# A change to a kernel

A Trainium2 kernel in Tile. Each change is traced through the code before it is run; then its result is given, and at the end why.

## The inputs

From the reference program:

~~~python
D_MODEL = 1024
BATCH = 1
SEQ = 256
DEPTH = 2
CHUNK = 64
N_MIXERS = 2
N_CONV_LAYERS = (DEPTH + 1) // 2
N_RET_LAYERS = DEPTH // 2
CONV_WIDTH = 31
RET_HEADS = 4
RET_QK_DIM = D_MODEL
RET_V_DIM = 2 * D_MODEL
RET_HEAD_QK = RET_QK_DIM // RET_HEADS
RET_HEAD_V = RET_V_DIM // RET_HEADS
ROPE_BASE = 10000.0
N_GROUPS = 4
EXPERTS_PER_GROUP = 8
N_EXPERTS = N_GROUPS * EXPERTS_PER_GROUP
TOP_K_IN_GROUP = 2
EXPERT_FF = D_MODEL // 2
DEEPNORM_ALPHA = (2.0 * DEPTH) ** 0.25
DEEPNORM_BETA = (8.0 * DEPTH) ** -0.25
LN_EPS = 1e-5
kernel_name = "hybrid_conv_retention_hmoe_deepnorm"
_drawn_inputs = setup_inputs
def setup_inputs(seed: int = 0) -> dict:
    key = jax.random.key(seed)
    ks = jax.random.split(key, 26)
    D, F = D_MODEL, EXPERT_FF
    nrm = jax.random.normal
    f32 = jnp.float32
    x = nrm(ks[0], (BATCH, SEQ, D), f32)
    offset = jax.random.randint(ks[1], (BATCH, 1), 0, 4096, dtype=jnp.int32)
    positions = (offset + jnp.arange(SEQ, dtype=jnp.int32)[None, :]).astype(jnp.int32)
    Lc, Lr = N_CONV_LAYERS, N_RET_LAYERS
    return {
        "x": x,
        "positions": positions,
        "conv_w_pw1": nrm(ks[2], (Lc, D, 2 * D), f32) * D ** -0.5,
        "conv_b_pw1": nrm(ks[3], (Lc, 2 * D), f32) * 0.02,
        "conv_w_dw": nrm(ks[4], (Lc, CONV_WIDTH, D), f32) * CONV_WIDTH ** -0.5,
        "conv_b_dw": nrm(ks[5], (Lc, D), f32) * 0.02,
        "conv_ln_g": 1.0 + 0.05 * nrm(ks[6], (Lc, D), f32),
        "conv_ln_b": nrm(ks[7], (Lc, D), f32) * 0.02,
        "conv_w_pw2": nrm(ks[8], (Lc, D, D), f32) * D ** -0.5 * DEEPNORM_BETA,
        "conv_b_pw2": nrm(ks[9], (Lc, D), f32) * 0.02,
        "ret_w_qkvg": nrm(ks[10], (Lr, D, 2 * RET_QK_DIM + 2 * RET_V_DIM), f32) * D ** -0.5,
        "ret_gn_g": 1.0 + 0.05 * nrm(ks[11], (Lr, RET_V_DIM), f32),
        "ret_gn_b": nrm(ks[12], (Lr, RET_V_DIM), f32) * 0.02,
        "ret_w_o": nrm(ks[13], (Lr, RET_V_DIM, D), f32) * RET_V_DIM ** -0.5 * DEEPNORM_BETA,
        "ln1_g": 1.0 + 0.05 * nrm(ks[14], (DEPTH, D), f32),
        "ln1_b": nrm(ks[15], (DEPTH, D), f32) * 0.02,
        "ln2_g": 1.0 + 0.05 * nrm(ks[16], (DEPTH, D), f32),
        "ln2_b": nrm(ks[17], (DEPTH, D), f32) * 0.02,
        "moe_w_grp": nrm(ks[18], (DEPTH, D, N_GROUPS), f32) * D ** -0.5,
        "moe_b_grp": nrm(ks[19], (DEPTH, N_GROUPS), f32) * 0.01,
        "moe_w_route": nrm(ks[20], (DEPTH, D, N_EXPERTS), f32) * D ** -0.5,
        "moe_b_route": nrm(ks[21], (DEPTH, N_EXPERTS), f32) * 0.01,
        "moe_w_gate": nrm(ks[22], (DEPTH, N_EXPERTS, D, F), f32) * D ** -0.5,
        "moe_w_up": nrm(ks[23], (DEPTH, N_EXPERTS, D, F), f32) * D ** -0.5,
        "moe_w_down": nrm(ks[24], (DEPTH, N_EXPERTS, F, D), f32) * F ** -0.5 * DEEPNORM_BETA,
    }
def setup_inputs(seed=0):
    import zlib
    import numpy as np
    out = dict(_drawn_inputs(seed))
    spreads = {}
    factors = {'conv_b_pw1': 5.773,
     'conv_b_dw': 4.317,
     'conv_ln_g': 3.234,
     'conv_ln_b': 6.319,
     'conv_b_pw2': 3.246,
     'ret_gn_g': 4.44,
     'ret_gn_b': 8.0,
     'moe_b_grp': 8.0,
     'moe_b_route': 6.7}
    for name, (base, spread) in spreads.items():
        noise = np.random.default_rng([zlib.crc32(name.encode()), seed]).standard_normal(out[name].shape)
        drawn = base * np.exp(spread * noise) if base else spread * noise
        out[name] = __import__('jax').numpy.asarray(drawn.astype(out[name].dtype))
    for name, factor in factors.items():
        out[name] = (out[name] * factor).astype(out[name].dtype)
    return out
~~~

## The kernel

This version passes the check below. Parts that the changes do not touch are left out, as marked.

~~~python
import math
from collections import deque
from contextlib import ExitStack
import concourse.bass as bass
import concourse.tile as tile
from concourse import mybir
from concourse.masks import make_identity
from concourse._compat import with_exitstack
F32 = mybir.dt.float32
F32R = mybir.dt.float32r
BF = mybir.dt.bfloat16
I32 = mybir.dt.int32
AF = mybir.ActivationFunctionType
OP = mybir.AluOpType
AX = mybir.AxisListType
P = 128
D = 1024
T = 256
KT = 8
DEPTH = 2
NE = 32
FF = 512
CAP = 64
CW = 31
NH = 4
VD = 2048
ALPHA = (2.0 * DEPTH) ** 0.25
EPS = 1e-5
RING = 12
OVER_AT = 22
T4 = 9
SPLIT = 4
PAIRED = 14
WARM = [11, 8, 8, 0, 2, 0, 2, 3]
YB = 2
TAPS_PE = [2, 2, 2, 2, 2, 2, 2, 14]
TAPS_POOL = [11, 12, 11, 8, 12, 11, 12, 7]
NCC = 262
GT = 5
DG = 2
RW = 2 * DEPTH * KT
GATED_AT = 12
DKN = 384
class Weights:
    def __init__(self, nc, ringp, splitp, pieces):
        self.nc, self.ringp, self.splitp, self.pieces = nc, ringp, splitp, pieces
        self.loaded = 0
        self.tiles, self.parts = {}, {}
        self.order = [2 * i + j for i, (_, sp) in enumerate(pieces) if sp for j in range(2)]
        self.nsplit = 0
        self.nused = 0
        self.at = 0
        self.between = []
        self.stop = len(pieces)
    def load(self, n=1):
        for _ in range(n):
            if self.loaded == len(self.pieces):
                return
            src = self.pieces[self.loaded][0]
            t = self.ringp.tile([P, 2048], F32, tag="ring", name=f"w{self.loaded}")
            if isinstance(src, list):
                v = t.rearrange("p (g a b) -> p g a b", g=2, b=P)
                for g in range(2):
                    self.nc.sync.dma_start(v[:, g], src[g])
                    if self.between:
                        self.between.pop(0)()
            else:
                v = t.rearrange("p (a b) -> p a b", a=src.shape[1])
                self.nc.sync.dma_start(v, src)
            self.tiles[self.loaded] = v
            self.loaded += 1
    def ahead(self, n, pool=False):
        while self.nsplit - self.nused < n and self.nsplit < len(self.order):
            u = self.order[self.nsplit]
            i, j = divmod(u, 2)
            if i >= min(self.loaded, self.stop):
                return
            w = self.tiles[i][:, 2 * j:2 * j + 2]
            hi = self.splitp.tile([P, 2, 512], F32R, tag="hi", name=f"h{u}")
            lo = self.splitp.tile([P, 2, 512], F32R, tag="lo", name=f"l{u}")
            self.nc.scalar.activation(hi, w, AF.Copy)
            (self.nc.gpsimd if pool else self.nc.vector).tensor_tensor(lo, w, hi.bitcast(F32), op=OP.subtract)
            self.parts[u] = (hi, lo)
            self.nsplit += 1
            if j:
                self.tiles.pop(i)
                self.load()
    def half(self):
        u = self.order[self.nused]
        self.nused += 1
        self.at = u // 2 + 1
        return self.parts.pop(u)
    def take(self):
        i = self.at
        self.at += 1
        return self.tiles.pop(i)
def col_pieces(w, cols, rows, split):
    v = w.rearrange("(k p) f -> p k f", p=P)
    return [(v[:, 4 * r:4 * r + 4, 512 * c:512 * c + 512], split) for c, r in zip(cols, rows)]
@with_exitstack
def trunk(ctx, tc, a, out):
    nc = tc.nc
    ET = mybir.EngineType
    V, S, G, PE = nc.vector, nc.scalar, nc.gpsimd, nc.tensor
    ctx.enter_context(tc.manual_schedule(engines={ET.PE, ET.Activation, ET.DVE, ET.Pool}))
    consts = ctx.enter_context(tc.tile_pool(name="consts", bufs=1))
    ringp = ctx.enter_context(tc.tile_pool(name="ring", bufs=RING))
    splitp = ctx.enter_context(tc.tile_pool(name="split", bufs=SPLIT))
    small = ctx.enter_context(tc.tile_pool(name="small", bufs=2))
    handp = ctx.enter_context(tc.tile_pool(name="hand", bufs=4))
    psum = ctx.enter_context(tc.tile_pool(name="psum", bufs=2, space=bass.MemoryType.PSUM))
    def acc1(name):
        return psum.tile([P, 512], F32, tag="acc", name=name, bufs=4)
    def hand(name, dt):
        return handp.tile([P, 4, T], dt, tag="hd", name=name)
    def sm1(name, dt=F32):
        return psum.tile([P, 512], dt, tag="sm", name=name, bufs=4)
    pieces = []
    pw1 = a["conv_w_pw1"][0].rearrange("(k p) f -> p k f", p=P)
    for c in range(KT):
        pieces.append(([pw1[:, :, g * D + c * P:g * D + c * P + P] for g in (1, 0)], False))
    pieces += col_pieces(a["conv_w_pw2"][0], [0, 1, 0, 1], [0, 0, 1, 1], True)
    plan = {}
    def planned(e, q, *steps):
        plan.setdefault((e, q), []).extend(steps)
    for p in range(NE // 2):
        e, both = 2 * p + 2, (2 * p, 2 * p + 1)
        planned(e - 1, 0, ("turn", e - 2))
        if p < PAIRED:
# ... lines 130 to 132 left out
            if p < PAIRED - 1:
                planned(e + 1, 0, ("down", both, 2))
                planned(e + 1, 1, ("down", both, 3), ("parts", p))
                planned(e + 2, 0, ("scatter", p))
            else:
                planned(e, 3, ("down", both, 2), ("down", both, 3))
                planned(e + 1, 0, ("parts", p))
                planned(e + 1, 2, ("scatter", p))
        else:
            if both[1] < NE - 1:
                planned(e, 0, ("turn", e - 1))
            for x in both:
                if x < NE - 2:
                    planned(x + 1, 1, ("down", (x,), 0))
                    planned(x + 1, 2, ("down", (x,), 1))
                    planned(x + 1, 3, ("down", (x,), 2))
                    planned(*((x + 2, 0) if x % 2 == 0 else (x + 1, 3)), ("down", (x,), 3))
    planned(NE - 2, 3, ("begin", 0))
    planned(NE - 1, 0, ("parts", NE // 2 - 2))
    planned(NE - 1, 2, *[("down", (NE - 2,), k) for k in (0, 1)])
    planned(NE - 1, 3, ("scatter", NE // 2 - 2), *[("down", (NE - 2,), k) for k in (2, 3)])
    planned(NE, 0, *[("down", (NE - 1,), k) for k in range(4)])
    def moe_pieces(L):
        wg = a["moe_w_gate"][L].rearrange("e (p k) f -> e p k f", k=KT)
        wu = a["moe_w_up"][L].rearrange("e (p k) f -> e p k f", k=KT)
        wd = a["moe_w_down"][L].rearrange("e (p k) f -> e p k f", k=4)
        o = []
        for e in range(NE + 1):
            for q in range(4):
                if e < NE:
                    o.append(((wg, wu)[q % 2][e, :, q // 2 * 4:q // 2 * 4 + 4, :], True))
                for step in plan.get((e, q), ()):
                    if step[0] == "down" and step[2] % 2 == 0:
                        o += [(wd[x, :, step[2]:step[2] + 2, :], False) for x in step[1]]
        return o
    pieces += moe_pieces(0)
    ends = [len(pieces)]
    pieces += col_pieces(a["ret_w_qkvg"][0], [c for c in range(12) for _ in range(2)], [0, 1] * 12, True)
    pieces += col_pieces(a["ret_w_o"][0], [0, 1] * 4, [0, 0, 1, 1, 2, 2, 3, 3], True)
    pieces += moe_pieces(1)
    ends.append(len(pieces))
    W = Weights(nc, ringp, splitp, pieces)
    cur = consts.tile([P, 2, D], F32, name="cur")
    cstk = ExitStack()
    cp = cstk.enter_context(tc.tile_pool(name="conv", bufs=1))
    pt = cp.tile([P, KT, 36], F32, name="pt")
    S.dma_start(pt, a["conv_par"])
    xT = cp.tile([P, KT, T], F32, tag="xTt", name="xT")
    def load_x(q):
        nc.sync.dma_start(xT[:, 4 * q:4 * q + 4], a["xT"][:, 4 * q:4 * q + 4])
    load_x(0)
    W.between.append(lambda: load_x(1))
    W.load(3)
    for tt in range(2):
        nc.sync.dma_start(cur[:, tt], a["x"][0, tt * P:(tt + 1) * P, :])
    cc = consts.tile([P, NCC], F32, name="cc")
    nc.sync.dma_start(cc, a["cc"])
    wrt = consts.tile([P, DEPTH, KT, 36], F32, name="wrt")
    nc.sync.dma_start(wrt, a["router_w"])
    lnr = consts.tile([RW, P], F32, name="lnr")
    nc.sync.dma_start(lnr, a["ln2_rows"])
    brt = consts.tile([1, DEPTH, 36], F32, name="brt")
# ... lines 195 to 197 left out
    slot = cc[:, 257:258]
# ... lines 199 to 201 left out
    onesb = consts.tile([P, P], BF, name="onesb")
    V.memset(onesb, 1.0)
    def warm(n, after=None):
        if not n:
            return
        ps = sm1("warm").rearrange("p (a b) -> p a b", a=4)
        if after is not None:
            PE.matmul(ps[:, 0, 0:1], onesf, after[:, 0:1], start=True, stop=True)
        for _ in range(n):
            PE.matmul(ps, onesb, onesb[:, None, :].to_broadcast([P, 4, P]), start=True, stop=True)
    warm(WARM[0])
    ident = consts.tile([P, P], F32, name="ident")
    make_identity(nc, ident)
    identb = consts.tile([P, P], BF, name="identb")
    G.tensor_copy(identb, ident)
    onesf = consts.tile([P, P], F32, name="onesf")
    G.memset(onesf, 1.0)
    epsc = consts.tile([P, 1], F32, name="epsc")
    G.memset(epsc, EPS)
    hpi = consts.tile([P, 1], F32, name="hpi")
    G.memset(hpi, math.pi / 2)
    triub = consts.tile([P, P], BF, name="triub")
    cosT = consts.tile([P, T], F32, name="cosT")
    sinT = consts.tile([P, T], F32, name="sinT")
    def cut(t):
        return [t[:, n:n + 512] for n in range(0, t.shape[1], 512)]
    def row_bcast(src, n):
        return bass.AP(tensor=src.tensor, offset=src.offset, ap=[[0, P], [1, n]])
    def spread_rows(L, o):
        for n in range(4):
            ps = sm1(f"row{L}{n}")
            for k in range(4):
                q = L * 2 * KT + n * 4 + k
                PE.matmul(ps[:, k * P:(k + 1) * P], ident[:RW, q:q + 1].to_broadcast([RW, P]), lnr, start=True, stop=True)
            S.activation(o[:, n * 512:(n + 1) * 512], ps, AF.Copy)
    def layer_stats(tt, halves, name):
        st = small.tile([P, 2, 6], F32, tag="bst", name=name + "st")
        for n in range(2):
            V.bn_stats(st[:, n], halves[n])
        mv = small.tile([P, 2], F32, tag="mv", name=name + "mv")
        V.bn_aggr(mv, st)
        std = small.tile([P, 1], F32, tag="std", name=name + "sd")
        S.activation(std, mv[:, 1:2], AF.Sqrt, bias=epsc)
        return mv, std
    def layer_norm(tt, halves, g, b, st):
        mv, std = st
        r = small.tile([P, 1], F32, tag="rst", name=f"r{tt}")
        for n in range(2):
            hs = slice(n * 512, (n + 1) * 512)
            V.scalar_tensor_tensor(cur[:, tt, hs], halves[n], mv[:, 0:1], g[n], op0=OP.subtract, op1=OP.mult)
            if n == 0:
                V.reciprocal(r, std)
        for n in range(2):
            hs = slice(n * 512, (n + 1) * 512)
            V.scalar_tensor_tensor(cur[:, tt, hs], cur[:, tt, hs], r, b[n], op0=OP.mult, op1=OP.add)
    def preload(f):
        t = small.tile([P, 1], F32, tag="pre", name="pre")
        S.activation(t, epsc, f)
    def transposes(tt, evac):
        v = cur[:, tt].rearrange("t (k p) -> t k p", p=P)
        for q in range(2):
            ps = sm1(f"tr{tt}{q}").rearrange("p (a b) -> p a b", a=4)
            for k in range(4):
                PE.transpose(ps[:, k], v[:, q * 4 + k], ident)
            evac(ps, tt, q)
# ... lines 267 to 276 left out
        def top(v, bits):
            m, ex = math.frexp(v)
            return math.ldexp(math.floor(m * 2.0 ** bits) / 2.0 ** bits, ex)
# ... lines 280 to 286 left out
        def rnd(o, i, m):
            G.tensor_scalar(o, i, m, None, op0=OP.add)
            G.tensor_scalar(o, o, m, None, op0=OP.subtract)
        def sub(part, c):
            G.tensor_scalar(tmp, part, c, None, op0=OP.mult)
            G.tensor_tensor(ang, ang, tmp, op=OP.subtract)
# ... lines 293 to 309 left out
        def finish():
            S.activation(sinT, ang, AF.Sin)
            S.activation(tmp, ang, AF.Abs)
            S.activation(cosT, tmp, AF.Sin, bias=hpi, scale=-1.0)
        return finish
    mark = {}
    def conv(front):
# ... lines 317 to 320 left out
        h = cp.tile([P, KT, T + CW - 1], F32, tag="h", name="h")
        G.memset(h[:, :, 0:CW - 1], 0.0)
        cv = cp.tile([P, KT, T], F32, name="cv")
        shift = cp.tile([P, T], F32, name="shift")
        dgs, sums, gps, ws, sqs, pws = {}, {}, {}, {}, {}, {}
        stat = sm1("stat")
        def taps(c):
            a, b = TAPS_PE[c], TAPS_PE[c] + TAPS_POOL[c]
            return range(a), range(a, b), range(b, CW)
        def tap(c, k):
            return h[:, c, k:k + T], pt[:, c, k:k + 1]
        def diags(c):
            n = TAPS_PE[c]
            dgs[c] = cp.tile([P, n, P], F32, tag=f"dg{n}", bufs=DG if n < 6 else 1, name=f"dg{c}")
            for k in range(n):
                if c < 4 or c == KT - 1:
                    V.tensor_scalar(dgs[c][:, k], ident, pt[:, c, k:k + 1], None, op0=OP.mult)
                else:
                    S.activation(dgs[c][:, k], ident, AF.Copy, scale=pt[:, c, k:k + 1])
        def pointwise(c):
            w = W.take()
            ps = sm1(f"pw1_{c}").rearrange("p (a b) -> p a b", a=2)
            for g in range(2):
                for kt in range(KT):
                    PE.matmul(ps[:, 1 - g], w[:, g, kt], xT[:, kt], start=kt == 0, stop=kt == KT - 1)
                    if g == 0 and kt == 5 and c:
                        pe_taps(c - 1)
            W.load()
            pws[c] = ps
        def sigmoid(c):
            sg = cp.tile([P, T], F32, tag="sg", name=f"sg{c}", bufs=2)
            S.activation(sg, pws[c][:, 1], AF.Sigmoid, bias=pt[:, c, 35:36])
            return sg
        def gated(c, sg):
            ps = pws.pop(c)
            V.scalar_tensor_tensor(h[:, c, CW - 1:], ps[:, 0], pt[:, c, 34:35], sg, op0=OP.add, op1=OP.mult)
        def pe_taps(c):
            sums[c] = (acc1(f"dwa{c}"), acc1(f"dwb{c}"))
            n = TAPS_PE[c]
            for k in range(n):
                PE.matmul(sums[c][0][:, :T], dgs[c][:, k], tap(c, k)[0], start=k == 0, stop=k == n - 1,
                          skip_group_check=True)
        def side_taps(c, lo, hi):
            for k in list(taps(c)[1])[lo:hi]:
                src, wk = tap(c, k)
                if c not in gps:
                    gps[c] = cp.tile([P, T], F32, tag="gp", name=f"gp{c}", bufs=2)
                    S.activation(gps[c], src, AF.Identity, bias=pt[:, c, 31:32], scale=wk)
                else:
                    t = cp.tile([P, T], F32, tag="gt", name=f"gt{c}_{k}", bufs=GT)
                    S.activation(t, src, AF.Copy, scale=wk)
                    G.tensor_tensor(gps[c], gps[c], t, op=OP.add)
        def main_taps(c, lo, hi):
            for i, k in list(enumerate(taps(c)[2]))[lo:hi]:
                src, wk = tap(c, k)
                o = sums[c][1 if i < 2 else 1 - i % 2][:, :T]
                if i:
                    V.scalar_tensor_tensor(o, src, wk, o, op0=OP.mult, op1=OP.add)
                elif c > 1:
                    V.scalar_tensor_tensor(o, src, wk, shift, op0=OP.mult, op1=OP.add)
                else:
                    V.tensor_scalar(o, src, wk, None, op0=OP.mult)
        def merge(c, part):
            V.tensor_tensor(cv[:, c], sums[c][1 - part][:, :T], cv[:, c] if part else gps[c], op=OP.add)
        def square(c):
            sqs[c] = cp.tile([P, T], F32, tag="sq", name=f"sq{c}", bufs=2)
            S.activation(sqs[c], cv[:, c], AF.Square)
        def stats(c):
            for tt in range(2):
                for i, src in enumerate((cv[:, c], sqs[c])):
                    at = tt * 2 + i
                    PE.matmul(stat[:, at:at + 1], src[:, tt * P:(tt + 1) * P], onesf[:, 0:1],
                              start=c == 0 and at == 0, stop=c == KT - 1, skip_group_check=True)
        def residual(tt):
            for n in range(2):
                PE.matmul(accs[tt][n], ident, cur[:, tt, n * 512:(n + 1) * 512], start=True, stop=False)
# ... lines 397 to 436 left out
        W.ahead(4, pool=True)
# ... lines 438 to 446 left out
        st = small.tile([P, 2, 2], F32, tag="cst", name="cst")
        V.tensor_scalar(st, stat[:, 0:4].rearrange("p (a b) -> p a b", a=2), 1.0 / D, None, op0=OP.mult)
        var = small.tile([P, 2, 2], F32, tag="cst", name="cvar")
# ... lines 450 to 456 left out
        dg = cp.tile([P, n, P], F32, tag=f"dg{n}", name="dgs")[:, 0:4].rearrange("p (i t) c -> p i t c", i=2)
        rows = sm1("rows").rearrange("p (i t) -> p i t", i=2)
        for i in (1, 0):
            for tt in range(2):
                V.tensor_scalar(dg[:, i, tt], ident, st[:, tt, i:i + 1], None, op0=OP.mult)
                PE.matmul(rows[:, i, tt * P:(tt + 1) * P], onesf, dg[:, i, tt], start=True, stop=True)
        mr = cp.tile([P, T], F32, tag="sg", name="mr", bufs=2)
        S.activation(mr, rows[:, 0], AF.Copy)
        residual(1)
        sh = cp.tile([P, KT, T], F32R, tag="xTt", name="sh")
        sl = cp.tile([P, KT, T + CW - 1], F32R, tag="h", name="sl")[:, :, 0:T]
        def split(c):
            S.activation(sh[:, c], cv[:, c], AF.Copy)
            V.tensor_tensor(sl[:, c], cv[:, c], sh[:, c].bitcast(F32), op=OP.subtract)
        def scaled(c):
            V.tensor_tensor(cv[:, c], cv[:, c], rows[:, 1], op=OP.mult)
            (V if c < 2 else G).tensor_tensor(cv[:, c], cv[:, c], mr, op=OP.add)
        for c in range(3):
            scaled(c)
# ... lines 476 to 479 left out
            if c:
                split(c - 1)
        split(KT - 1)
        project(lambda kt: sh[:, kt], lambda kt: sl[:, kt], 2, accs)
        norms(accs, cut(lg), cut(lb), "lnc", front)
        cstk.close()
    def norms(accs, lg, lb, name, front, ahead=2):
        preload(AF.Sqrt)
        st = [layer_stats(0, accs[0], f"{name}0")]
        warm(WARM[3], st[0][0])
        W.ahead(ahead, pool=True)
        layer_norm(0, accs[0], lg, lb, st[0])
        front(0)
        st.append(layer_stats(1, accs[1], f"{name}1"))
        warm(WARM[4], st[1][0])
        W.ahead(3, pool=True)
        layer_norm(1, accs[1], lg, lb, st[1])
        front(1)
        W.ahead(4)
    def halves(tt):
        return [cur[:, tt, n * 512:(n + 1) * 512] for n in range(2)]
    def project(sh, sl, nk, accs, before=None, fresh=None):
        def mm(w, kq, j, n, tts, ks):
            hi, lo = w
            for tt in tts:
                ts = slice(tt * P, (tt + 1) * P)
                o = accs[tt][n]
                for k in ks:
                    kt = kq * 4 + j * 2 + k
                    l = kt == nk * 4 - 1
                    PE.matmul(o, sh(kt)[:, ts], hi[:, k], start=tt == fresh and kt == 0, stop=False)
                    PE.matmul(o, sh(kt)[:, ts], lo[:, k], start=False, stop=False)
                    PE.matmul(o, sl(kt)[:, ts], hi[:, k], start=False, stop=l)
        both = range(2)
        for kq in range(nk):
            if before:
                before(kq)
            if kq == 0:
                w = [[W.half() for j in both] for n in both]
                for n in both:
                    mm(w[n][0], kq, 0, n, both, [0])
                mm(w[0][0], kq, 0, 0, both, [1])
                W.ahead(1)
                mm(w[0][1], kq, 1, 0, both, both)
                W.ahead(2)
                mm(w[1][0], kq, 0, 1, both, [1])
                W.ahead(3)
                mm(w[1][1], kq, 1, 1, both, both)
                W.ahead(4)
            elif kq < nk - 1:
                for n in both:
                    for j in both:
                        mm(W.half(), kq, j, n, both, both)
                        W.ahead(4)
            else:
                w = [[W.half() for j in both] for n in both]
                for tt in both:
                    for n in both:
                        for j in both:
                            mm(w[n][j], kq, j, n, [tt], both)
    def ret_front():
        x = [[hand(f"x{p}{q}", F32R) for q in range(2)] for p in "hl"]
        ps0 = {}
        def low(ps, tt, q):
            ts = slice(tt * P, (tt + 1) * P)
            V.tensor_tensor(x[1][q][:, :, ts], ps, x[0][q][:, :, ts].bitcast(F32), op=OP.subtract)
        def evac(ps, tt, q):
            S.activation(x[0][q][:, :, tt * P:(tt + 1) * P], ps, AF.Copy)
            if tt == 0:
                ps0[q] = ps
            else:
                low(ps0[q], 0, q)
                low(ps, tt, q)
        def front(tt):
            transposes(tt, evac)
        mark["x"] = x
        return front
    def retention(front):
        x = mark["x"]
        def xh(kt):
            return x[0][kt // 4][:, kt % 4]
        def xl(kt):
            return x[1][kt // 4][:, kt % 4]
        with tc.tile_pool(name="ret", bufs=1) as rp:
            for tt in range(2):
                G.tensor_scalar(cur[:, tt], cur[:, tt], ALPHA, None, op0=OP.mult)
            def t4(name, dt=F32):
                return rp.tile([P, 2, 512], dt, tag="t4", bufs=T4, name=name)
            qk = [t4(f"qk{h}").rearrange("p a (b t) -> p (a b) t", t=T) for h in range(NH)]
            dms, gns, vv, gg, yh, yl = {}, {}, {}, {}, {}, {}
            def load_head(h):
                dms[h] = rp.tile([P, DKN], F32, tag="dm", name=f"dm{h}")
                nc.sync.dma_start(dms[h], a["decay"][h])
            def load_gn(h):
                gns[h] = rp.tile([P, 2, 512], F32, tag="gn", name=f"gn{h}")
                hs = slice(h * 512, (h + 1) * 512)
                nc.sync.dma_start(gns[h][:, 0], row_bcast(a["ret_gn_g"][0, hs], 512))
                nc.sync.dma_start(gns[h][:, 1], row_bcast(a["ret_gn_b"][0, hs], 512))
            def qk_chunk(c):
                ps = [acc1(f"qk{c}{i}").rearrange("p (b t) -> p b t", b=2) for i in range(2)]
                for j in range(4):
                    hi, lo = W.half()
                    for k in range(2):
                        kt = j * 2 + k
                        for ct in range(4):
                            cs = slice(ct * P, (ct + 1) * P)
                            o = ps[ct // 2][:, ct % 2]
                            PE.matmul(o, hi[:, k, cs], xh(kt), start=kt == 0 and ct % 2 == 0, stop=False,
                                      skip_group_check=True)
                            PE.matmul(o, hi[:, k, cs], xl(kt), start=False, stop=False, skip_group_check=True)
                            PE.matmul(o, lo[:, k, cs], xh(kt), start=False, stop=kt == KT - 1, skip_group_check=True)
                    W.ahead(4)
                for i in range(2):
                    v, o = ps[i], qk[(c % 2) * 2 + i][:, c // 2 * 2:c // 2 * 2 + 2]
                    t1 = rp.tile([P, 2, T], F32, tag="on", bufs=2, name=f"ro{c}{i}")
                    V.tensor_tensor(o, v, cosT[:, None, :].to_broadcast([P, 2, T]), op=OP.mult)
                    V.tensor_tensor(t1, v, sinT[:, None, :].to_broadcast([P, 2, T]), op=OP.mult)
                    G.tensor_tensor(o[:, 0], o[:, 0], t1[:, 1], op=OP.subtract)
                    G.tensor_tensor(o[:, 1], o[:, 1], t1[:, 0], op=OP.add)
            def vg_half(ps, half):
                for j in range(2):
                    hi, lo = W.half()
                    for k in range(2):
                        kt = half * 4 + j * 2 + k
                        for tt in range(2):
                            ts = slice(tt * P, (tt + 1) * P)
                            PE.matmul(ps[tt], xh(kt)[:, ts], hi[:, k], start=kt == 0, stop=False)
                            PE.matmul(ps[tt], xh(kt)[:, ts], lo[:, k], start=False, stop=False)
                            PE.matmul(ps[tt], xl(kt)[:, ts], hi[:, k], start=False, stop=kt == KT - 1)
                    W.ahead(4)
            def scores(h):
                p = rp.tile([P, DKN], F32, tag="pT", name=f"pT{h}")
                ps = sm1(f"sc{h}")
                for jt in range(2):
                    js = slice(jt * P, (jt + 1) * P)
                    o = ps[:, 0:T] if jt == 0 else ps[:, T:T + P]
                    for d2 in range(2):
                        PE.matmul(o, qk[h][:, 2 + d2, js], qk[h][:, d2, jt * P:T], start=d2 == 0, stop=d2 == 1)
                V.tensor_tensor(p, ps[:, :DKN], dms[h], op=OP.mult)
                if h + 1 < NH:
                    load_head(h + 1)
                return p
            def attend(h, p):
                gg[h] = t4(f"gg{h}")
                for it in range(2):
                    po = sm1(f"o{h}{it}")
                    PE.matmul(po, p[:, it * P:(it + 1) * P], vv[h][:, 0], start=True, stop=it == 0)
                    if it:
                        PE.matmul(po, p[:, T:T + P], vv[h][:, 1], start=False, stop=True)
                    st = small.tile([P, 6], F32, tag="ost", name=f"ost{h}{it}")
                    V.bn_stats(st, po)
                    mv = small.tile([P, 2], F32, tag="mv", name=f"omv{h}{it}")
                    V.bn_aggr(mv, st)
                    std = small.tile([P, 1], F32, tag="std", name=f"osd{h}{it}")
# ... lines 634 to 636 left out
                    r = small.tile([P, 1], F32, tag="rst", name=f"or{h}{it}")
# ... lines 638 to 641 left out
            def gate(h, ps):
                for tt in range(2):
                    sg = rp.tile([P, 512], F32, tag="on", bufs=2, name=f"sg{h}{tt}")
                    S.activation(sg, ps[tt], AF.Silu)
                    V.tensor_tensor(gg[h][:, tt], gg[h][:, tt], sg, op=OP.mult)
            def y_tiles(h):
                yh[h], yl[h] = [t4(f"y{p}{h}", F32R).rearrange("p a (b t) -> p (a b) t", t=T) for p in "hl"]
                for tt in range(2):
                    ps = sm1(f"yt{h}{tt}").rearrange("p (a b) -> p a b", a=4)
                    for k in range(4):
                        PE.transpose(ps[:, k], gg[h][:, tt, k * P:(k + 1) * P], ident)
                    ts = slice(tt * P, (tt + 1) * P)
                    S.activation(yh[h][:, :, ts], ps, AF.Copy)
                    V.tensor_tensor(yl[h][:, :, ts], ps, yh[h][:, :, ts].bitcast(F32), op=OP.subtract)
            load_head(0)
            load_gn(0)
            for c in range(4):
                qk_chunk(c)
            p = {}
            for c in range(4, 12):
                ps = [acc1(f"vg{c}{tt}") for tt in range(2)]
                vg_half(ps, 0)
                if 0 <= c - 6 < NH:
                    attend(c - 6, p.pop(c - 6))
                if 0 <= c - 5 < NH:
                    p[c - 5] = scores(c - 5)
                if c >= 10:
                    y_tiles(c - 10)
                vg_half(ps, 1)
                if c < 8:
                    vv[c - 4] = t4(f"vv{c - 4}")
                    for tt in range(2):
                        S.activation(vv[c - 4][:, tt], ps[tt], AF.Copy)
                else:
                    gate(c - 8, ps)
            lg, lb = [hand(f"ln1{n}", F32).rearrange("p a t -> p (a t)") for n in "gb"]
            nc.sync.dma_start(lg, row_bcast(a["ln1_g"][1], D))
            nc.sync.dma_start(lb, row_bcast(a["ln1_b"][1], D))
            accs = [[acc1(f"wo_{tt}{n}") for n in range(2)] for tt in range(2)]
            for n in range(2):
                PE.matmul(accs[1][n], ident, cur[:, 1, n * 512:(n + 1) * 512], start=True, stop=False)
            def before(kq):
                if kq in (1, 2):
                    y_tiles(kq + 1)
            project(lambda kt: yh[kt // 4][:, kt % 4], lambda kt: yl[kt // 4][:, kt % 4], NH, accs, before, fresh=0)
            rows = halves(0)
            for n in range(2):
                V.tensor_tensor(rows[n], accs[0][n], rows[n], op=OP.add)
            norms([rows, accs[1]], cut(lg), cut(lb), "lnr", front)
    def moe_front(L):
        xT = []
        def evac(ps, tt, q):
            o = xT[q][:, :, tt * P:(tt + 1) * P]
            if tt and q:
                V.tensor_copy(o, ps)
            else:
                S.activation(o, ps, AF.Copy)
        def front(tt):
            if tt == 0:
                xT.extend(hand(f"xr{L}{q}", F32) for q in range(2))
                mark["lg"] = sm1("lg")[:, 0:72].rearrange("p (a b) -> p a b", a=2)
            lgp = mark["lg"]
            PE.matmul(lgp[:, tt], onesf[0:1, :], brt[0:1, L], start=True, stop=False, skip_group_check=True)
            transposes(tt, evac)
            ts = slice(tt * P, (tt + 1) * P)
            for kt in range(KT):
                PE.matmul(lgp[:, tt], xT[kt // 4][:, kt % 4, ts], wrt[:, L, kt], start=False, stop=kt == KT - 1,
                          skip_group_check=True)
        return front
    def moe(L, next_front):
        lgp = mark["lg"]
        with tc.tile_pool(name=f"moe{L}", bufs=1) as mp:
            x1h = mp.tile([P, 2, KT, P], F32R, name="x1h")
            x1l = mp.tile([P, 2, KT, P], F32R, name="x1l")
            comb = mp.tile([P, 2, NE], F32, name="comb")
            posm = mp.tile([P, 2, NE], F32, name="posm")
            posT = mp.tile([NE, T], BF, name="posT")
            flag = mp.tile([1, 1], I32, name="flag")
            with tc.tile_pool(name=f"exp{L}", bufs=1) as ep:
                for tt in range(2):
                    v = cur[:, tt].rearrange("t (p k) -> t p k", k=KT)
                    hv = x1h[:, tt].rearrange("t k p -> t p k")
                    lv = x1l[:, tt].rearrange("t k p -> t p k")
                    S.activation(hv, v, AF.Copy)
                    G.tensor_tensor(lv, v, hv.bitcast(F32), op=OP.subtract)
                route(L, ep, lgp, comb, posm, posT, flag)
                fin = experts(L, ep, x1h, x1l, comb, posm, posT, flag)
                norms([fin[0], fin[1]], *mark["ln2"], f"lnm{L}", next_front(), 4)
    def route(L, ep, lg, comb, posm, posT, flag):
        space = ep.tile([P, 1024], F32, tag="gl", name=f"route{L}")
        used = [0]
        def words(n):
            used[0] += n
            return space[:, used[0] - n:used[0]]
        def t2(n):
            t = words(2 * n)
            return t.rearrange("p (a b) -> p a b", a=2) if n > 1 else t
        def t2b():
            return words(NE).bitcast(BF).rearrange("p (a b) -> p a b", a=2)
        def bc(x, n):
            return x[:, :, None].to_broadcast([P, 2, n])
        def first_max(x, n, is_first=OP.is_equal):
            m = t2(1)
            V.tensor_reduce(m, x, op=OP.max, axis=AX.X)
            warm(WARM[6], m)
            eq = t2(n)
            V.tensor_tensor(eq, x, bc(m, n), op=OP.is_equal)
            V.scalar_tensor_tensor(eq, eq, -64.0, iota[:, None, :n].to_broadcast([P, 2, n]), op0=OP.mult, op1=OP.add)
            f = t2(1)
            V.tensor_reduce(f, eq, op=OP.min, axis=AX.X)
            warm(WARM[7], f)
            V.tensor_tensor(eq, eq, bc(f, n), op=is_first)
            return m, eq
# ... lines 755 to 769 left out
        pp = sm1("pos")[:, 0:64].rearrange("p (a b) -> p a b", a=2)
        PE.matmul(pp[:, 0], triub, mb[:, 0], start=True, stop=True)
        PE.matmul(pp[:, 1], onesb, mb[:, 0], start=True, stop=False)
        PE.matmul(pp[:, 1], triub, mb[:, 1], start=False, stop=True)
        V.tensor_tensor(m2, m2, m1, op=OP.subtract)
        ex = t2(1)
        S.activation(ex, m2, AF.Exp)
        V.scalar_tensor_tensor(posm, pp, 1.0, mask, op0=OP.add, op1=OP.mult)
        def rest():
            pg = t2(1)
# ... lines 780 to 785 left out
            V.tensor_tensor(oh2, oh2, bc(ex, 32), op=OP.mult)
            V.tensor_tensor(comb, oh1, oh2, op=OP.add)
            posb = t2b()
            V.tensor_copy(posb, posm)
            over = t2b()
            V.tensor_scalar(over, posm, CAP + 1.0, None, op0=OP.is_ge)
            def turned():
                pt = sm1("posT", BF)
                for tt in range(2):
                    PE.transpose(pt[:NE, tt * P:(tt + 1) * P], posb[:, tt], identb)
                fp = sm1("flag")
                PE.matmul(fp[:1, 0:64], onesb[:, 0:1], over.rearrange("p a b -> p (a b)"), start=True, stop=True)
                V.tensor_copy(posT, pt[:NE, :T])
                ff = words(1)[:1]
                V.tensor_reduce(ff, fp[:1, 0:64], op=OP.add, axis=AX.X)
                V.tensor_copy(flag, ff)
            return turned
        mark["rest"] = rest
    def experts(L, ep, x1h, x1l, comb, posm, posT, flag):
        xg, gsl, gls, hs, s0, ys, ohs, gus, wds = {}, {}, {}, {}, {}, {}, {}, {}, {}
        def one_hots(pr):
            o = ep.tile([P, 2, 2, CAP], F32R, tag="oh", name=f"oh{pr}", bufs=2)
            V.tensor_tensor(o, iota1[:, None, None, :CAP].to_broadcast([P, 2, 2, CAP]),
                            posm[:, :, 2 * pr:2 * pr + 2, None].to_broadcast([P, 2, 2, CAP]), op=OP.is_equal)
            ohs[pr] = o
        def gather(pr, qs=range(4)):
            o = ohs[pr]
            if 0 in qs:
                xg[pr] = ep.tile([P, KT, 2, 2 * CAP], F32R, tag="xg", name=f"xg{pr}", bufs=2)
            x = xg[pr]
            for q in qs:
                ps = sm1(f"gp{pr}{q}").rearrange("p (k e h c) -> p k e h c", k=2, e=2, h=2)
                for k in range(2):
                    for h, src in enumerate((x1h, x1l)):
                        for tt in range(2):
                            PE.matmul(ps[:, k, :, h], src[:, tt, q * 2 + k], o[:, tt], start=tt == 0, stop=tt == 1)
                S.activation(x[:, q * 2:q * 2 + 2], ps.rearrange("p k e h c -> p k e (h c)"), AF.Copy)
        def gate_up(e, i):
            j, m = divmod(i, 2)
            if i == 0:
                gus[e] = [acc1(f"gu{e}{m}") for m in range(2)]
            for b in range(2):
                hi, lo = W.half()
                for k in range(2):
                    kt = j * 4 + b * 2 + k
                    l = xg[e // 2][:, kt, e % 2]
                    PE.matmul(gus[e][m], l, hi[:, k], start=kt == 0, stop=False)
                    PE.matmul(gus[e][m], l, lo[:, k], start=False, stop=kt == KT - 1)
                if i < 3 or b == 0:
                    W.ahead(4)
        def hidden(e, m):
            if m == 0:
                gls[e] = ep.tile([CAP, 2, 512], F32, tag="gl", name=f"gl{e}")
            gl = gls[e]
            S.activation(gl[:, m], gus[e][m][CAP:P], AF.Copy)
            V.tensor_tensor(gl[:, m], gus[e][m][0:CAP], gl[:, m], op=OP.add)
            if m == 0:
                return
            gus.pop(e)
            S.activation(gl[:, 0], gl[:, 0], AF.Silu)
            hs[e] = ep.tile([CAP, 4, P], F32, tag="h", name=f"h{e}")
            V.tensor_tensor(hs[e].rearrange("s k p -> s p k"), gl[:, 0].rearrange("s (p k) -> s p k", k=4),
                            gl[:, 1].rearrange("s (p k) -> s p k", k=4), op=OP.mult)
            W.ahead(4)
        def turn(e):
            h = hs[e]
            ps = sm1(f"hT{e}")
            p = ps[:, 0:256].rearrange("p (k c) -> p k c", k=4)
            for k in range(4):
                PE.transpose(p[:, k], h[:, k], ident[:CAP, :CAP])
            if e % 2 == 0:
                pr, gp = e // 2, ps[:, 256:258]
                for tt in range(2):
                    PE.matmul(gp, ohs[pr][:, tt].rearrange("p j c -> p (j c)").bitcast(F32), comb[:, tt, e:e + 2],
                              start=tt == 0, stop=tt == 1)
            hs[e] = ep.tile([P, 4, CAP], F32, tag="h32", name=f"h32{e}", bufs=3)
            S.activation(hs[e], p, AF.Copy)
            if e % 2 == 0:
                gsl[pr] = ep.tile([P, 1], F32, tag="gsl", name=f"gsl{pr}", bufs=2)
                for j in range(2):
                    js = slice(j * CAP, (j + 1) * CAP)
                    V.tensor_copy(gsl[pr][js], gp[js, j:j + 1])
# ... lines 868 to 881 left out
        def places(pr):
            sp = sm1(f"sp{pr}")
            for j in range(2):
                e = 2 * pr + j
                PE.matmul(sp[j * CAP:(j + 1) * CAP, :T], identb[:NE, e:e + 1].to_broadcast([NE, CAP]), posT,
                          start=True, stop=True)
            s0[pr] = ep.tile([P, T], F32R, tag="s0", name=f"s0{pr}", bufs=2)
            V.tensor_scalar(s0[pr], sp[:, :T], slot, None, op0=OP.is_equal)
        def parts(pr):
            g = gsl[pr]
            yh, yl = [hand(f"y{p}{pr}", F32R).rearrange("p a t -> p (a t)").rearrange("p (n c) -> p n c", n=2) for p in "hl"]
            for n in range(2):
                S.activation(yh[:, n], ys[pr][n], AF.Copy, scale=g)
                V.scalar_tensor_tensor(yl[:, n], ys[pr][n], g, yh[:, n].bitcast(F32), op0=OP.mult, op1=OP.subtract)
            ys[pr] = (yh, yl)
        def scatter(pr, on=None):
            for tt in range(2):
                for n in range(2):
                    held = on and tt in on
                    ps = on[tt][n] if held else sm1(f"sc{pr}{tt}{n}")
                    for i in range(2):
                        PE.matmul(ps, s0[pr][:, tt * P:(tt + 1) * P], ys[pr][i][:, n], start=not held and i == 0,
                                  stop=i == 1 and (pr == NE // 2 - 1 or not held))
                    if not held:
                        o = halves(tt)[n]
                        V.tensor_tensor(o, ps, o, op=OP.add)
        def begin(tt):
            fin[tt] = [sm1(f"fin{tt}{n}") for n in range(2)]
            for n in range(2):
                PE.matmul(fin[tt][n], ident, halves(tt)[n], start=True, stop=False)
        def run(e, q):
            for what, *step in plan.get((e, q), ()):
                if what == "down":
                    down(*step)
                elif what == "turn":
                    turn(*step)
                elif what == "begin":
                    begin(*step)
                elif what == "parts":
                    places(*step)
                    parts(*step)
                else:
                    scatter(*step, fin)
        fin = {}
        W.stop = ends[L]
        one_hots(0)
        warm(WARM[5])
        gather(0, range(2))
        turned = mark["rest"]()
        one_hots(1)
        for e in range(NE):
            p = e // 2
            if e == OVER_AT:
                rv = nc.values_load(flag[0:1, 0:1], min_val=0, max_val=T * NE)
                big = ep.tile([P, 2048], F32, tag="xg", name="ovx", bufs=2)
                mid = [ep.tile([P, 1024], F32, tag="gl", name="ovgl")[:CAP], hand("ovy", F32).rearrange("p a t -> p (a t)")[:CAP]]
                row = ep.tile([P, T], F32, tag="s0", name="ovs", bufs=2)
                pair = [acc1(f"ov{n}") for n in range(2)]
                with tc.If(rv > 0):
                    overflow(L, x1h, x1l, comb, posm, big, mid, row, pair)
            for q in range(4):
                gate_up(e, q)
                if e == 0 and q == 0:
                    turned()
                    for tt in range(2):
                        G.tensor_scalar(cur[:, tt], cur[:, tt], ALPHA, None, op0=OP.mult)
                if q == 0 and e % 2 == 0 and 0 < e < NE - 2:
                    one_hots(p + 1)
                if e == 0 and q == 1:
                    gather(0, range(2, 4))
                if q > 1:
                    hidden(e, q - 2)
                run(e, q)
                if e == NE - 2 and q == 0:
                    rows = ep.tile([P, 2048], F32, tag="xg", name=f"rows{L}", bufs=2)
                    spread_rows(L, rows)
            if e % 2 == 0 and e + 2 < NE:
                gather(p + 1)
            if L == 0 and e == 0:
                mark["rot"] = rotary_tables()
            if L == 0 and e == 4:
                mark["rot"]()
        p = NE // 2 - 1
        places(p)
        turn(NE - 1)
        run(NE, 0)
        begin(1)
        parts(p)
        scatter(p, fin)
        rows = cut(rows)
        mark["ln2"] = rows[0:2], rows[2:4]
        W.stop = len(pieces)
        return fin
    def overflow(L, x1h, x1l, comb, posm, big, mid, row, pair):
        wg = a["moe_w_gate"][L].rearrange("e (p k) f -> e p k f", k=KT)
        wu = a["moe_w_up"][L].rearrange("e (p k) f -> e p k f", k=KT)
        wd = a["moe_w_down"][L].rearrange("e (p k) f -> e p k f", k=4)
        x32 = [x1h.bitcast(F32), x1l.bitcast(F32)]
        with tc.For_i(0, NE) as e:
            es = bass.ds(e, 1)
            pe, ce = big[:, 1920:1922], big[:, 1922:1924]
            nc.vector.tensor_copy(pe, posm[:, :, es].rearrange("p a b -> p (a b)"))
            nc.vector.tensor_copy(ce, comb[:, :, es].rearrange("p a b -> p (a b)"))
            for r in range(1, T // CAP):
                o = big[:, 1536:1664].rearrange("p (a c) -> p a c", a=2)
                nc.vector.tensor_tensor(o, iota1[:, None, r * CAP:(r + 1) * CAP].to_broadcast([P, 2, CAP]),
                                        pe[:, :, None].to_broadcast([P, 2, CAP]), op=OP.is_equal)
                xg = big[:, 0:512].rearrange("p (k c) -> p k c", k=KT)
                ps = sm1(f"og{r}").rearrange("p (k c) -> p k c", k=KT)
                for kt in range(KT):
                    for i in range(4):
                        nc.tensor.matmul(ps[:, kt], x32[i // 2][:, i % 2, kt], o[:, i % 2], start=i == 0, stop=i == 3)
                nc.vector.tensor_copy(xg, ps)
                gp = sm1(f"ogs{r}")
                for tt in range(2):
# ... lines 997 to 1004 left out
                gu = pair
                for m, wsrc in enumerate((wg, wu)):
                    for kt in range(KT):
                        w = big[:, 512 + kt % 2 * 512:1024 + kt % 2 * 512]
                        nc.sync.dma_start(w, wsrc[es, :, kt, :].rearrange("o p f -> (o p) f"))
                        nc.tensor.matmul(gu[m][:CAP], xg[:, kt], w, start=kt == 0, stop=kt == KT - 1)
                sg = mid[0][:, 0:512]
                nc.scalar.activation(sg, gu[0][:CAP], AF.Silu)
# ... lines 1013 to 1036 left out
    def out_front():
        def front(tt):
            for n in range(2):
                nc.sync.dma_start(out[0, tt * P:(tt + 1) * P, n * 512:(n + 1) * 512], halves(tt)[n])
        return front
# ... lines 1042 to 1053 left out
    dm = np.zeros((NH, P, DKN), np.float32)
# ... lines 1055 to 1075 left out
_INS = ["x", "positions", "conv_w_pw1", "conv_w_pw2", "conv_b_pw2", "ret_w_qkvg", "ret_gn_g", "ret_gn_b", "ret_w_o",
        "ln1_g", "ln1_b", "moe_w_gate", "moe_w_up", "moe_w_down"]
def kernel(**inputs):
# ... lines 1079 to 1083 left out
    for n, v in _layout(inputs).items():
# ... lines 1085 to 1087 left out
        aps[n] = nc.dram_tensor(f"in_{n}_dram", v.shape, mybir.dt.from_np(v.dtype), kind="ExternalInput").ap()
    out = nc.dram_tensor("out_0_dram", (1, T, D), F32, kind="ExternalOutput").ap()
# ... lines 1090 to 1094 left out
~~~

## The check

Each version is built for the chip and then run in the instruction-level simulator with its race detector on. The run must end, and the outputs must be finite and agree with the reference within bounds. A version can fail by a data race, a semaphore race, a deadlock, NaN or inf, wrong values, a read of memory that it has not written, or a refusal by the build. The simulator fills memory that was never written with NaN and refuses most reads of bytes that still belong to an earlier tile. Tile gives a tile its slot at its first write; tiles of one tag take their slots in the order in which the code first writes them, while other ready work may be reordered; a deadlock over slots is found when the kernel is built.

## Change 1, to the kernel above

~~~diff
--- before.py
+++ after.py
@@ -31,6 +31,8 @@
 T4 = 9
 SPLIT = 4
 PAIRED = 14
+AH = 2
+ROWS_AT = (29, 0)
 WARM = [11, 8, 8, 0, 2, 0, 2, 3]
 YB = 2
 TAPS_PE = [2, 2, 2, 2, 2, 2, 2, 14]
@@ -41,6 +43,7 @@
 RW = 2 * DEPTH * KT
 GATED_AT = 12
 DKN = 384
+RET_ORDER = [4, 0, 1, 2, 3, 5, 6, 7, 8, 9, 10, 11]
 class Weights:
     def __init__(self, nc, ringp, splitp, pieces):
         self.nc, self.ringp, self.splitp, self.pieces = nc, ringp, splitp, pieces
@@ -167,7 +170,7 @@
         return o
     pieces += moe_pieces(0)
     ends = [len(pieces)]
-    pieces += col_pieces(a["ret_w_qkvg"][0], [c for c in range(12) for _ in range(2)], [0, 1] * 12, True)
+    pieces += col_pieces(a["ret_w_qkvg"][0], [c for c in RET_ORDER for _ in range(2)], [0, 1] * 12, True)
     pieces += col_pieces(a["ret_w_o"][0], [0, 1] * 4, [0, 0, 1, 1, 2, 2, 3, 3], True)
     pieces += moe_pieces(1)
     ends.append(len(pieces))
@@ -492,7 +495,8 @@
         front(0)
         st.append(layer_stats(1, accs[1], f"{name}1"))
         warm(WARM[4], st[1][0])
-        W.ahead(3, pool=True)
+        if ahead < 4:
+            W.ahead(3, pool=True)
         layer_norm(1, accs[1], lg, lb, st[1])
         front(1)
         W.ahead(4)
@@ -548,10 +552,26 @@
             if tt == 0:
                 ps0[q] = ps
             else:
-                low(ps0[q], 0, q)
                 low(ps, tt, q)
+        def first(tt, *parts):
+            ts = slice(tt * P, (tt + 1) * P)
+            for kt in range(KT):
+                for w, lo in parts:
+                    PE.matmul(mark["v0"][tt], x[w][kt // 4][:, kt % 4, ts], mark["w0"][kt // 2][lo][:, kt % 2],
+                              start=kt == 0 and w == 0 and lo == 0, stop=w == 1 and kt == KT - 1)
         def front(tt):
+            if tt:
+                for q in range(2):
+                    low(ps0[q], 0, q)
             transposes(tt, evac)
+            if tt == 0:
+                mark["v0"] = [acc1(f"v0{n}") for n in range(2)]
+                mark["w0"] = [W.half() for _ in range(4)]
+                first(0, (0, 0))
+                first(0, (0, 1))
+            else:
+                first(0, (1, 0))
+                first(1, (0, 0), (0, 1), (1, 0))
         mark["x"] = x
         return front
     def retention(front):
@@ -655,10 +675,13 @@
                     V.tensor_tensor(yl[h][:, :, ts], ps, yh[h][:, :, ts].bitcast(F32), op=OP.subtract)
             load_head(0)
             load_gn(0)
+            vv[0] = t4("vv0")
+            for tt in range(2):
+                S.activation(vv[0][:, tt], mark["v0"][tt], AF.Copy)
             for c in range(4):
                 qk_chunk(c)
             p = {}
-            for c in range(4, 12):
+            for c in range(5, 12):
                 ps = [acc1(f"vg{c}{tt}") for tt in range(2)]
                 vg_half(ps, 0)
                 if 0 <= c - 6 < NH:
@@ -711,7 +734,7 @@
     def moe(L, next_front):
         lgp = mark["lg"]
         with tc.tile_pool(name=f"moe{L}", bufs=1) as mp:
-            x1h = mp.tile([P, 2, KT, P], F32R, name="x1h")
+            x1h = mp.tile([P, 2, KT, P], F32R, tag="x1h", name="x1h")
             x1l = mp.tile([P, 2, KT, P], F32R, name="x1l")
             comb = mp.tile([P, 2, NE], F32, name="comb")
             posm = mp.tile([P, 2, NE], F32, name="posm")
@@ -725,7 +748,7 @@
                     S.activation(hv, v, AF.Copy)
                     G.tensor_tensor(lv, v, hv.bitcast(F32), op=OP.subtract)
                 route(L, ep, lgp, comb, posm, posT, flag)
-                fin = experts(L, ep, x1h, x1l, comb, posm, posT, flag)
+                fin = experts(L, mp, ep, x1h, x1l, comb, posm, posT, flag)
                 norms([fin[0], fin[1]], *mark["ln2"], f"lnm{L}", next_front(), 4)
     def route(L, ep, lg, comb, posm, posT, flag):
         space = ep.tile([P, 1024], F32, tag="gl", name=f"route{L}")
@@ -801,7 +824,7 @@
                 V.tensor_copy(flag, ff)
             return turned
         mark["rest"] = rest
-    def experts(L, ep, x1h, x1l, comb, posm, posT, flag):
+    def experts(L, mp, ep, x1h, x1l, comb, posm, posT, flag):
         xg, gsl, gls, hs, s0, ys, ohs, gus, wds = {}, {}, {}, {}, {}, {}, {}, {}, {}
         def one_hots(pr):
             o = ep.tile([P, 2, 2, CAP], F32R, tag="oh", name=f"oh{pr}", bufs=2)
@@ -952,8 +975,8 @@
                 if q > 1:
                     hidden(e, q - 2)
                 run(e, q)
-                if e == NE - 2 and q == 0:
-                    rows = ep.tile([P, 2048], F32, tag="xg", name=f"rows{L}", bufs=2)
+                if (e, q) == ROWS_AT:
+                    rows = mp.tile([P, 2048], F32, tag="x1h", name=f"rows{L}")
                     spread_rows(L, rows)
             if e % 2 == 0 and e + 2 < NE:
                 gather(p + 1)
@@ -967,10 +990,11 @@
         run(NE, 0)
         begin(1)
         parts(p)
+        W.stop = len(pieces)
+        W.ahead(AH, pool=True)
         scatter(p, fin)
         rows = cut(rows)
         mark["ln2"] = rows[0:2], rows[2:4]
-        W.stop = len(pieces)
         return fin
     def overflow(L, x1h, x1l, comb, posm, big, mid, row, pair):
         wg = a["moe_w_gate"][L].rearrange("e (p k) f -> e p k f", k=KT)
~~~

### Trace

1. The diff, hunk by hunk.
   - `AH = 2`, `ROWS_AT = (29, 0)` and `RET_ORDER` are new constants.
   - The piece list for `ret_w_qkvg` takes column chunk 4 first, then 0-3 and 5-11.
   - `norms` skips its middle `W.ahead(3, pool=True)` when `ahead` is 4.
   - `ret_front` takes four weight halves, opens two "acc" PSUM tiles `v0`, multiplies inside `front`, and moves the tt=0 `low` calls.
   - `retention` evacuates `v0` into `vv[0]` (tag "t4"), and its v/g loop starts at 5.
   - `x1h` gets an explicit tag. `rows` moves from tag "xg" in `ep` at (30,0) to tag "x1h" in `mp` at (29,0), and `experts` gains `mp`.
   - `W.stop = len(pieces)` moves before the last scatter, with `W.ahead(AH, pool=True)` after it.

2. Weight order. Does every `W.half()` meet its own columns? `col_pieces` emits rows 0 and 1 of chunk 4, then of 0, 1, 2, 3, 5 and on. Consumption begins with `mark["w0"] = [W.half() for _ in range(4)]`, which is two pieces of two halves, so chunk 4 with kt 0-1, 2-3, 4-5, 6-7. Then `qk_chunk(0..3)` takes four halves each, and `for c in range(5, 12)` takes two per `vg_half`, twice. In total 4 + 16 + 28 = 48 halves = 24 pieces, matching 12 chunks of two pieces. `w_o` follows unchanged.

3. Are four halves split before `front(0)` pops them? After `run(NE, 0)` every gate, up and down piece of layer 0 has been consumed, so `nsplit - nused` is 0 and the next piece is the first one of `ret_w_qkvg`. With `W.stop` now `len(pieces)`, `W.ahead(2, pool=True)` splits two units. `norms(..., next_front(), 4)` runs `W.ahead(4, pool=True)` before `front(0)`, splitting two more. These come from two pieces of a twelve-slot ring. Part of the loading in `down` is left out; the old `qk_chunk(0)` also popped four halves from this same place. `parts` therefore has keys for all four pops.

4. Split slots: hi and lo have `SPLIT` = 4 each. The four units fill them all, held by `first` until `front(1)`. Could something between request a fifth? After `front(0)`, `nused` has grown by 4, so the old `W.ahead(3, pool=True)` would have issued Activation writes into slots that PE frees only in `front(1)`, whose transposes need evacuations from Activation behind those writes: a cycle. The guard `if ahead < 4:` removes it for this call. The next request is `W.ahead(4)` after `front(1)`. PE has by then been given every matmul that reads `w0`, and none of those waits on the later Activation or Vector instruction. The other two `norms` calls use ahead=2 with fronts that take no halves, so they keep the old line.

5. `first`, run by hand. For tt=0, `first(0, (0, 0))` starts at kt=0 with w=0, lo=0 and adds xh·hi over kt 0-7. `(0, 1)` adds xh·lo with no start. In `front(1)`, `(1, 0)` adds xl·hi and stops at kt=7. For tt=1, kt is the outer loop: at kt=0 the (0,0) term starts, the (0,1) and (1,0) terms add, and at kt=7 the (1,0) term stops last. One start and one stop per group, covering the same three products as `vg_half`. Each `acc1` is [P,512] F32, one whole bank, so the open `v0[0]` group shares no zero region with the transposes or warm matmuls between. The Trainium skill's "PSUM — Partial Sum Buffer" page puts that region at the bank times the written quadrants, so nothing clears its bits.

6. Who writes x before `first` reads it? The tt=0 slice of `x[0]` is written by `S.activation` in `evac` during `transposes(0, evac)`, before `first(0, (0, 0))`. The tt=0 slice of `x[1]` is written by `low(ps0[q], 0, q)`, now at the head of `front(1)`, before `first(0, (1, 0))`. The tt=1 slices come from `evac` with tt=1, before `first(1, ...)`. All names exist: `x` is the closure's own list and `mark["v0"]` is set in `front(0)`. Operands are F32R on both sides, as in `vg_half`.

7. The "sm" banks: four slots. `fin` holds four at the end of the experts. Layer norm 0 frees two, which tr00 and tr01 take and keep until the `low` calls in `front(1)`. `warm(WARM[4], ...)` with count 2 then needs a slot while `fin[1]` holds the other two. Does PE stall forever there? `layer_norm(1, ...)` on Vector reads `fin[1]` and needs only its statistics and Activation's square root, both given earlier; it does not need the warm result. It frees both. Next on Vector come the two `low` calls, whose inputs PE and Activation finished in `front(0)`; they free tr00 and tr01, and the tt=1 transposes find slots. No cycle.

8. The "acc" banks, also four. The last gate/up pair is read by `hidden(31, 0)` and `hidden(31, 1)`. The last down results are read by `parts(p)` before `front(0)`; `down` is partly left out, but `parts` replaces `ys[pr]` with SBUF tiles. `v0` takes two. `qk_chunk(0)` takes two more while `S.activation(vv[0][:, tt], mark["v0"][tt], AF.Copy)`, issued ahead of it, frees the first pair. The following chunk can proceed.

9. "hd" slots: four. `x` needs four, first written in the order x[0][0], x[0][1], x[1][0], x[1][1]. The last `parts` pair is freed by `scatter(p, fin)`, issued on PE before the transposes. The moved `low` calls keep that order.

10. "t4" slots, nine. `vv[0]` is now first written before `qk`, yet the live set at c=5 is unchanged: four qk plus vv0. With `c < 8` the loop writes vv1, vv2 and vv3 for c = 5, 6, 7. `attend(0)` at c=6 reads vv0. The skipped c=4 trip did only the v projection, as c-5 and c-6 were negative there. Nothing is lost.

11. `rows` over `x1h`. Both are 2048 four-byte words per partition, in one slot with bufs=1. Are there readers of `x1h` after (29,0)? Gather runs when `e % 2 == 0 and e + 2 < NE`, last at the end of e=28 for pair 15. `overflow` runs at e=22. After that, scatter reads `s0` and `ys`, and turn reads `ohs` and `comb`. The slot's release thus hangs only on PE matmuls already issued, and Activation's first write in `spread_rows` waits for them. At (29,0) `fin` is not open, since `begin(0)` is at (30,3), so the four row banks pass through "sm". `mp` outlives `norms`, which reads `rows`. The former "xg" use vanishes and no space is added.

12. The earlier `W.ahead(AH, pool=True)`: Activation writes hi and Pool writes lo, all in SBUF, so Pool touches no PSUM. Its slots were freed by `gate_up(31)`, and its ring data depends on DMAs whose slots earlier takes free. Neither waits on `scatter`. In layer 1 `nsplit == len(order)`, making it a no-op.

13. Forecast. The riskiest new access is PE holding all four split slots across `front(0)` and `front(1)`; it is closed by `if ahead < 4:`. The reuse of `x1h` by `rows` is closed by the last gather at e=28. No fault was found, so the version should pass; what remains open is the left-out parts of `down`.

Verdict before the run: it passes the check (chance of passing: 89 in 100).

### Result

The version passed the check.

## Why change 1 passed

A near version deadlocked:

~~~text
DeadlockException: Deadlock detected!
Tile h412_6260 (needed by I-6262, InstActivation from kernel.py::83) is waiting for a slot of tag 'hi' of pool 'split' (bufs=4); all of that tag's slots are held by h408_6193, h409_6197, h410_6203, h411_6207.
Tile w218_6268 (needed by I-6269, InstDMACopy from kernel.py::71) is waiting for a slot of tag 'ring' of pool 'ring' (bufs=12); all of that tag's slots are held by w206_5985, w207_5992, w208_6015, w209_6021, w210_6045, w211_6086, w212_6105, w213_6136, w214_6154, w215_6160, w216_6201, w217_6211.
[cut]
~~~

From that version to this one (the hunks that bear on the fault; 6 others are left out):

~~~diff
--- before.py
+++ after.py
@@ -495,5 +496,6 @@
         st.append(layer_stats(1, accs[1], f"{name}1"))
         warm(WARM[4], st[1][0])
-        W.ahead(3, pool=True)
+        if ahead < 4:
+            W.ahead(3, pool=True)
         layer_norm(1, accs[1], lg, lb, st[1])
         front(1)
@@ -551,23 +553,24 @@
                 ps0[q] = ps
             else:
-                low(ps0[q], 0, q)
                 low(ps, tt, q)
-        def first(tt, parts):
+        def first(tt, *parts):
             ts = slice(tt * P, (tt + 1) * P)
-            for i, (w, lo) in enumerate(parts):
-                for kt in range(KT):
-                    xs = x[w][kt // 4][:, kt % 4, ts]
-                    ws = mark["w0"][kt // 2][lo][:, kt % 2]
-                    PE.matmul(mark["v0"][tt], xs, ws, start=i == 0 and kt == 0 and w == 0 and lo == 0,
-                              stop=w == 1 and kt == KT - 1)
+            for kt in range(KT):
+                for w, lo in parts:
+                    PE.matmul(mark["v0"][tt], x[w][kt // 4][:, kt % 4, ts], mark["w0"][kt // 2][lo][:, kt % 2],
+                              start=kt == 0 and w == 0 and lo == 0, stop=w == 1 and kt == KT - 1)
         def front(tt):
+            if tt:
+                for q in range(2):
+                    low(ps0[q], 0, q)
             transposes(tt, evac)
             if tt == 0:
                 mark["v0"] = [acc1(f"v0{n}") for n in range(2)]
                 mark["w0"] = [W.half() for _ in range(4)]
-                first(0, [(0, 0), (0, 1)])
+                first(0, (0, 0))
+                first(0, (0, 1))
             else:
-                first(0, [(1, 0)])
-                first(1, [(0, 0), (0, 1), (1, 0)])
+                first(0, (1, 0))
+                first(1, (0, 0), (0, 1), (1, 0))
         mark["x"] = x
         return front
~~~

The weakest place is the split pool. `mark["w0"] = [W.half() for _ in range(4)]` in `front(0)` raises `nused` by 4, but `SPLIT` is 4 and PE's last reads of those tiles come in `front(1)`. Any split requested between the two fronts puts a wait for a PE release ahead of work that PE needs.

In the near version `norms` ran `W.ahead(3, pool=True)` there on every call. Twelve conv pieces and 192 pieces of the first expert layer put the first `ret_w_qkvg` piece at 204, so h408 to h411 are the four tiles popped into `w0`, and h412 is the next unit. Its Activation write waits for them. The copies of the tt=1 transposes stand behind it in Activation's fixed order, and `first(1, ...)` needs those copies before PE lets `w0` go. That closes the cycle. The wait of w218 is a consequence: w206 leaves the ring only after its halves are split.

`if ahead < 4:` skips that request for the expert-layer calls; `W.ahead(4)` then comes after `front(1)`, when no PE read of `w0` remains to be written. In the kernel before the change the request was empty on the layer 0 call, since `W.ahead(4, pool=True)` had already brought the count to four and no front popped halves. The deciding rule, that a slot waits for its tile's release under manual order, comes from the code and the message.

On a chip. No chip run of this version is shown, and a pass in the simulator leaves that open.

The trace in hindsight. Step 4 decided it: it named the fifth request, the four held slots, the Activation copies behind it and the guard, which is the cycle the near version's message reports. The counts hold: 4 + 16 + 28 = 48 halves, the last gather at the end of e=28, and 2048 words for `rows`. Steps 3 and 8 rested partly on `down`, whose whole definition is left out, not a part of it as they say, for the ring's loading and for the release of its results; the pass settles both for the simulator. No second fault was named.

To carry over. When a change pops split tiles earlier and holds them across a stretch of code, check every prefetch in that stretch: a lower count of outstanding units can turn a formerly empty request into one for a slot whose release waits on later work of the requesting engine.
